# First weight pair of the gate/up phase: hand-ordered instruction stream on TensorE, VectorE and ScalarE, with finer interleaving of the activation-block builder

A Trainium2 kernel in Tile, reviewed for correctness before it was run.

## The reference

~~~python
import math
import jax, jax.numpy as jnp
from jax import lax
import numpy as np
D_MODEL = 1024
BATCH = 1
SEQ = 1024
DEPTH = 1
CHUNK = 64
MIX_W = D_MODEL
FOX_W = MIX_W // 2
LRU_W = MIX_W - FOX_W
FOX_HEADS = 8
FOX_HD = FOX_W // FOX_HEADS
LRU_BLOCKS = 8
LRU_BW = LRU_W // LRU_BLOCKS
LRU_C = 8.0
CONV_K = 4
D_FF = 4 * D_MODEL
Q_BLOCK = 128
LN_EPS = 1e-5
DN_ALPHA = (2.0 * DEPTH) ** 0.25
DN_BETA = (8.0 * DEPTH) ** -0.25
Q_OFF = 0
K_OFF = Q_OFF + FOX_W
V_OFF = K_OFF + FOX_W
LX_OFF = V_OFF + FOX_W
LG_OFF = LX_OFF + LRU_W
FG_OFF = LG_OFF + LRU_W
IN_COLS = FG_OFF + FOX_HEADS
kernel_name = "fox_rglru_macaron_deepnorm_block"
def layer_norm(x, g, b):
    xf = x.astype(jnp.float32)
    mu = jnp.mean(xf, axis=-1, keepdims=True)
    var = jnp.mean(jnp.square(xf - mu), axis=-1, keepdims=True)
    y = (xf - mu) * lax.rsqrt(var + LN_EPS) * g.astype(jnp.float32) + b.astype(jnp.float32)
    return y.astype(x.dtype)
def swiglu(x, w_gate, w_up, w_down):
    return (jax.nn.silu(x @ w_gate) * (x @ w_up)) @ w_down
def forgetting_attention(q, k, v, fg_logit):
    seq = q.shape[1]
    scale = 1.0 / math.sqrt(FOX_HD)
    cum = jnp.cumsum(jax.nn.log_sigmoid(fg_logit.astype(jnp.float32)), axis=1)
    cum = cum.transpose(0, 2, 1)
    qh = q.transpose(0, 2, 1, 3)
    kh = k.transpose(0, 2, 1, 3)
    vh = v.transpose(0, 2, 1, 3)
    outs = []
    for i in range(seq // Q_BLOCK):
        q0, q1 = i * Q_BLOCK, (i + 1) * Q_BLOCK
        s = jnp.einsum('bhqd,bhkd->bhqk', qh[:, :, q0:q1], kh[:, :, :q1],
                       preferred_element_type=jnp.float32) * scale
        s = s + cum[:, :, q0:q1, None] - cum[:, :, None, :q1]
        mask = jnp.arange(q0, q1)[:, None] >= jnp.arange(q1)[None, :]
        s = jnp.where(mask, s, -1e30)
        p = jax.nn.softmax(s, axis=-1).astype(vh.dtype)
        outs.append(jnp.einsum('bhqk,bhkd->bqhd', p, vh[:, :, :q1]))
    return jnp.concatenate(outs, axis=1)
def causal_depthwise_conv(u, w, b):
    y = lax.conv_general_dilated(u, w[:, None, :], window_strides=(1,), padding=[(CONV_K - 1, 0)],
                                 dimension_numbers=('NWC', 'WIO', 'NWC'),
                                 feature_group_count=u.shape[-1])
    return y + b
def _lin_rec_combine(c1, c2):
    a1, b1 = c1
    a2, b2 = c2
    return a1 * a2, a2 * b1 + b2
def rg_lru(u, wa, ba, wx, bx, lam):
    bsz, seq, width = u.shape
    ub = u.reshape(bsz, seq, LRU_BLOCKS, LRU_BW)
    r = jax.nn.sigmoid(jnp.einsum('bshi,hij->bshj', ub, wa) + ba).reshape(bsz, seq, width)
    gi = jax.nn.sigmoid(jnp.einsum('bshi,hij->bshj', ub, wx) + bx).reshape(bsz, seq, width)
    log_a = -LRU_C * r.astype(jnp.float32) * jax.nn.softplus(-lam.astype(jnp.float32))
    a = jnp.exp(log_a)
    bterm = jnp.sqrt(-jnp.expm1(2.0 * log_a)) * (gi * u).astype(jnp.float32)
    _, h = lax.associative_scan(_lin_rec_combine, (a, bterm), axis=1)
    return h.astype(u.dtype)
def setup_inputs(seed: int = 0) -> dict:
    key = jax.random.key(seed)
    ks = iter(jax.random.split(key, 32))
    f32 = jnp.float32
    def nrm(shape, scale):
        return jax.random.normal(next(ks), shape, f32) * scale
    d_in, d_ff = D_MODEL ** -0.5, D_FF ** -0.5
    x = jax.random.normal(next(ks), (BATCH, SEQ, D_MODEL), f32)
    w_in = nrm((DEPTH, D_MODEL, IN_COLS), d_in)
    w_in = w_in.at[:, :, V_OFF:V_OFF + FOX_W].multiply(DN_BETA)
    a0 = jax.random.uniform(next(ks), (DEPTH, LRU_W), f32, 0.9, 0.999)
    p = a0 ** (1.0 / LRU_C)
    lru_lambda = jnp.log(p) - jnp.log1p(-p)
    return {
        "x": x,
        "ffn1_w_gate": nrm((DEPTH, D_MODEL, D_FF), d_in),
        "ffn1_w_up": nrm((DEPTH, D_MODEL, D_FF), d_in),
        "ffn1_w_down": nrm((DEPTH, D_FF, D_MODEL), d_ff * DN_BETA),
        "ln1_g": 1.0 + nrm((DEPTH, D_MODEL), 0.02),
        "ln1_b": nrm((DEPTH, D_MODEL), 0.02),
        "w_in": w_in,
        "b_forget": 3.0 + nrm((DEPTH, FOX_HEADS), 0.1),
        "conv_w": nrm((DEPTH, CONV_K, LRU_W), CONV_K ** -0.5),
        "conv_b": nrm((DEPTH, LRU_W), 0.02),
        "rg_wa": nrm((DEPTH, LRU_BLOCKS, LRU_BW, LRU_BW), LRU_BW ** -0.5),
        "rg_ba": nrm((DEPTH, LRU_BLOCKS, LRU_BW), 0.02),
        "rg_wx": nrm((DEPTH, LRU_BLOCKS, LRU_BW, LRU_BW), LRU_BW ** -0.5),
        "rg_bx": nrm((DEPTH, LRU_BLOCKS, LRU_BW), 0.02),
        "lru_lambda": lru_lambda,
        "w_out": nrm((DEPTH, MIX_W, D_MODEL), (MIX_W ** -0.5) * DN_BETA),
        "ln2_g": 1.0 + nrm((DEPTH, D_MODEL), 0.02),
        "ln2_b": nrm((DEPTH, D_MODEL), 0.02),
        "ffn2_w_gate": nrm((DEPTH, D_MODEL, D_FF), d_in),
        "ffn2_w_up": nrm((DEPTH, D_MODEL, D_FF), d_in),
        "ffn2_w_down": nrm((DEPTH, D_FF, D_MODEL), d_ff * DN_BETA),
        "ln3_g": 1.0 + nrm((DEPTH, D_MODEL), 0.02),
        "ln3_b": nrm((DEPTH, D_MODEL), 0.02),
    }
def reference(x, ffn1_w_gate, ffn1_w_up, ffn1_w_down, ln1_g, ln1_b, w_in, b_forget,
              conv_w, conv_b, rg_wa, rg_ba, rg_wx, rg_bx, lru_lambda, w_out,
              ln2_g, ln2_b, ffn2_w_gate, ffn2_w_up, ffn2_w_down, ln3_g, ln3_b):
    bsz, seq, _ = x.shape
    for l in range(DEPTH):
        x = layer_norm(DN_ALPHA * x + 0.5 * swiglu(x, ffn1_w_gate[l], ffn1_w_up[l], ffn1_w_down[l]),
                       ln1_g[l], ln1_b[l])
        z = x @ w_in[l]
        q = z[..., Q_OFF:Q_OFF + FOX_W].reshape(bsz, seq, FOX_HEADS, FOX_HD)
        k = z[..., K_OFF:K_OFF + FOX_W].reshape(bsz, seq, FOX_HEADS, FOX_HD)
        v = z[..., V_OFF:V_OFF + FOX_W].reshape(bsz, seq, FOX_HEADS, FOX_HD)
        fg = z[..., FG_OFF:FG_OFF + FOX_HEADS] + b_forget[l]
        fox = forgetting_attention(q, k, v, fg).reshape(bsz, seq, FOX_W)
        u = causal_depthwise_conv(z[..., LX_OFF:LX_OFF + LRU_W], conv_w[l], conv_b[l])
        rec = rg_lru(u, rg_wa[l], rg_ba[l], rg_wx[l], rg_bx[l], lru_lambda[l])
        lru = jax.nn.gelu(z[..., LG_OFF:LG_OFF + LRU_W]) * rec
        mix = jnp.concatenate([fox, lru], axis=-1) @ w_out[l]
        x = layer_norm(DN_ALPHA * x + mix, ln2_g[l], ln2_b[l])
        x = layer_norm(DN_ALPHA * x + 0.5 * swiglu(x, ffn2_w_gate[l], ffn2_w_up[l], ffn2_w_down[l]),
                       ln3_g[l], ln3_b[l])
    return x
_drawn_inputs = setup_inputs
def setup_inputs(seed=0):
    import zlib
    import numpy as np
    out = dict(_drawn_inputs(seed))
    spreads = {}
    factors = {'ln1_g': 2.671,
     'b_forget': 64.0,
     'rg_ba': 30.05,
     'rg_bx': 28.697,
     'ln2_g': 2.831,
     'ln2_b': 2.847,
     'ln3_g': 7.538,
     'ln3_b': 7.769}
    for name, (base, spread) in spreads.items():
        noise = np.random.default_rng([zlib.crc32(name.encode()), seed]).standard_normal(out[name].shape)
        drawn = base * np.exp(spread * noise) if base else spread * noise
        out[name] = __import__('jax').numpy.asarray(drawn.astype(out[name].dtype))
    for name, factor in factors.items():
        out[name] = (out[name] * factor).astype(out[name].dtype)
    return out
~~~

## The kernel before

This version passed the check below.

Parts that the change does not touch are left out, as marked.

~~~python
import math
from contextlib import ExitStack, contextmanager
import concourse.bass as bass
import concourse.tile as tile
from concourse import mybir
from concourse._compat import with_exitstack
from concourse.masks import make_identity
F32 = mybir.dt.float32
F32R = mybir.dt.float32r
I32 = mybir.dt.int32
AF = mybir.ActivationFunctionType
ALU = mybir.AluOpType
PSUM = bass.MemoryType.PSUM
DRAM = bass.MemoryType.DRAM
P = 128
D = 1024
T = 1024
FF = 4096
KT = D // P
NT = T // P
H = 512
FOX = 512
HEADS = 8
Q_OFF, K_OFF, V_OFF, LX_OFF, LG_OFF, FG_OFF = 0, 512, 1024, 1536, 2048, 2560
ALPHA = 2.0 ** 0.25
EPS = 1e-5
VW = 256 + 2 * HEADS
PRODUCTS = {
    1: (4, ("11", "22", ALU.add), ((0, 0, 1), (1, 1, 1))),
    2: (5, ("11", None, None), ((1, 0, 1), (1, 1, -1))),
    3: (0, ("12", "22", ALU.subtract), ((0, 1, 1), (1, 1, 1))),
    4: (3, ("21", "11", ALU.subtract), ((0, 0, 1), (1, 0, 1))),
    5: (6, ("22", None, None), ((0, 0, -1), (0, 1, 1))),
    6: (1, ("11", "12", ALU.add), ((1, 1, 1),)),
    7: (2, ("21", "22", ALU.add), ((0, 0, 1),)),
}
GELU_C = math.sqrt(2.0 / math.pi)
LINE = 64
EDGE = 40
def f32(ap):
    return ap.bitcast(F32)
class Block:
    def __init__(self, ctx, tc):
        self.tc, self.nc, self.ctx = tc, tc.nc, ctx
        self.n = 0
        self.A, self.xT = {}, {}
        def pool(name, bufs=1, **kw):
            return ctx.enter_context(tc.tile_pool(name=name, bufs=bufs, **kw))
        self.edge = pool("edge", side="right")
        self.edge.tile([P, EDGE], F32, name="edge")
        self.const = pool("const")
# ... lines 52 to 56 left out
        self.ident = self.const.tile([P, P], F32, name="ident")
        make_identity(nc, self.ident)
        self.eps = self.const.tile([P, 1], F32, name="eps")
        nc.vector.memset(self.eps, EPS)
    @contextmanager
    def pool(self, name, bufs=1, **kw):
        with self.tc.tile_pool(name=self.nm(name), bufs=bufs, reuse_waits="tile", **kw) as p:
            yield p
    @contextmanager
    def banks(self):
        with self.pool("bank", 6, space=PSUM) as ps, self.pool("sum", 2, space=PSUM) as xs:
            self.sum_bank = lambda: xs.tile([P, H], F32, tag="x", name=self.nm("x"))
            yield lambda: ps.tile([P, H], F32, tag="b", name=self.nm("b"))
    def fetch(self, dst, src):
        if self.fetched is None:
            self.fetched = self.nc.sync.dma_start(dst, src)
        else:
            with self.tc.issue_after(self.fetched.ins):
                self.fetched = self.nc.sync.dma_start(dst, src)
    def row(self):
        return self.rowp.tile([P, D], F32, tag="row", name=self.nm("row"))
# ... lines 78 to 83 left out
    def scale_acc(self, i):
        self.nc.scalar.activation(self.acc[i], self.acc[i], AF.Copy, scale=ALPHA)
    @contextmanager
    def psum(self):
        with self.pool("psS", 2, space=PSUM) as self.psS, self.pool("psA", 4, space=PSUM) as self.psA:
            yield
    def nm(self, s):
        self.n += 1
        return f"{s}_{self.n}"
    def s_tile(self):
        return self.psS.tile([P, 2, H], F32, tag="s", name=self.nm("s"))
# ... lines 95 to 97 left out
    def a_tile(self):
        return self.psA.tile([P, H], F32, tag="a", name=self.nm("a"))
    def raw(self, shape):
        return self.rawp.tile(shape, F32, tag="raw", name=self.nm("raw"))
    def split(self, src, shape, pool, tag):
        nc = self.nc
        hi = pool.tile(shape, F32R, tag=tag, name=self.nm("hi"))
        lo = pool.tile(shape, F32R, tag=tag, name=self.nm("lo"))
# ... lines 106 to 108 left out
    def split_ws(self, src, k):
        hi, lo = (self.wsp.tile([P, 4 * VW], F32R, tag="ws", name=self.nm("w"))[:, 0:D].rearrange("p (k c) -> p k c", k=k) for _ in range(2))
        self.nc.scalar.copy(hi, src)
        self.nc.vector.tensor_tensor(lo, src, f32(hi), ALU.subtract)
        return hi, lo
    def mm3(self, out, lhs, rhs, first, last, goes_on=False):
        mm = self.nc.tensor.matmul
        (ah, al), (bh, bl) = lhs, rhs
        mm(out, ah, bh, start=first, stop=False, skip_group_check=goes_on)
        mm(out, ah, bl, start=False, stop=False, skip_group_check=goes_on)
        return mm(out, al, bh, start=False, stop=last, skip_group_check=goes_on)
    def open_xT(self, pool, half):
        self.xT[half] = [[pool.tile([P, 4, H], F32R, tag=f"w{2 * n + l}", name=self.nm("xT")) for l in range(2)] for n in range(2)]
    def x_parts(self, half, k):
        return tuple(t[:, k % 4, :] for t in self.xT[half][k // 4])
    def to_xT(self, i, in_s):
        nc = self.nc
        cols = slice((i % 4) * P, (i % 4 + 1) * P)
        bank = self.s_banks() if in_s else self.a_tile
        for half in range(2):
            xh, xl = (t[:, :, cols] for t in self.xT[i // 4][half])
            pt = self.transposed(self.acc[i], half, bank)
            nc.scalar.copy(xh, pt)
            self.mark = nc.vector.tensor_tensor(xl, pt, f32(xh), ALU.subtract)
        self.scale_acc(i)
    def load_gb(self, g, b, gb):
        for t, v in zip(gb, (g, b)):
            self.fetch(t, bass.AP(tensor=v.tensor, offset=v.offset, ap=[[0, P], [1, D]]))
        self.nc.gpsimd.tensor_scalar(gb[0], gb[0], -1.0, 1.0, op0=ALU.mult, op1=ALU.mult)
        self.gb = gb
    def layer_norm(self, i):
        nc, v, gb = self.nc, self.nc.vector, self.gb
        a = self.acc[i]
        st = self.small.tile([P, 2, 6], F32, tag="st", name=self.nm("st"))
        for j in range(2):
            v.bn_stats(st[:, j, :], a[:, j * H:(j + 1) * H])
        s = self.small.tile([P, 8], F32, tag="ln", name=self.nm("ln"))
# ... lines 146 to 165 left out
    def open_blocks(self, pool, names):
        for n in names:
            t = tuple(pool.tile([P, KT if n == "1" else 4, H], F32R, name=self.nm("A" + n)) for _ in range(2))
            if n == "1":
                self.A["11"] = tuple(v[:, 0:4, :] for v in t)
                self.A["12"] = tuple(v[:, 4:KT, :] for v in t)
            else:
                self.A[n] = t
    def transposed(self, rows, half, bank):
        pt = bank()
        for k in range(4):
            c = (4 * half + k) * P
            self.nc.tensor.transpose(pt[:, k * P:(k + 1) * P], rows[:, c:c + P], self.ident)
        return pt.rearrange("p (k t) -> p k t", t=P)
    def block_parts(self, name, j, src):
        hi, lo = (t[:, :, j * P:(j + 1) * P] for t in self.A[name])
        self.nc.scalar.copy(hi, src)
        self.nc.vector.tensor_tensor(lo, src, f32(hi), ALU.subtract)
    def block_1(self, j, half, rows, bank):
        self.block_parts(("11", "12")[half], j, self.transposed(rows, half, bank))
    def blocks_2(self, rows, bank, t21, s):
        nc, v = self.nc, self.nc.vector
        r1, r2 = rows[0:4], rows[4:NT]
        for j in range(4):
            nc.scalar.copy(t21[j], self.transposed(r2[j], 0, bank))
            a22 = self.transposed(r2[j], 1, bank)
            v.tensor_tensor(s[j], a22, t21[j], ALU.add)
            self.block_parts("s1", j, s[j])
            self.block_parts("22", j, a22)
        yield
        a11 = []
        for j in range(4):
            a11.append(self.transposed(r1[j], 0, bank))
            v.tensor_tensor(s[j], s[j], a11[j], ALU.subtract)
            self.block_parts("s2", j, s[j])
            yield
        for j in range(4):
            v.tensor_tensor(t21[j], a11[j], t21[j], ALU.subtract)
            self.block_parts("s3", j, t21[j])
            yield
        for j in range(4):
            a12 = self.transposed(r1[j], 1, bank)
            v.tensor_tensor(s[j], a12, s[j], ALU.subtract)
            self.block_parts("s4", j, s[j])
            yield
    def gu_views(self, *ws):
        return [w.rearrange("(k p) f -> p k f", p=P) for w in ws]
    def first_raws(self, *ws):
        raws = [self.raw([P, KT, 2 * P]) for _ in ws]
        def load(half):
            ks = slice(4 * half, 4 * half + 4)
            for r, w in zip(raws, self.gu_views(*ws)):
                self.nc.sync.dma_start(r[:, ks, :], w[:, ks, 0:2 * P])
        return raws, load
    def gate_up(self, wg, wu, h_d, rows, bank, tp, wsp, raws, later=(), aside=None):
        nc, v = self.nc, self.nc.vector
        A = self.A
        def block(dt=F32):
            return wsp.tile([P, 4, P], dt, tag="ws", name=self.nm("ws"))
        def two_blocks():
            return block(F32R), block(F32R)
        def parts(src, to=None):
            hi, lo = to or two_blocks()
            nc.scalar.copy(hi, src)
            v.tensor_tensor(lo, src, f32(hi), ALU.subtract)
            return hi, lo
        def less(x, y):
            t = tp.tile([P, 4, P], F32, tag="t", name=self.nm("t"))
# ... lines 234 to 237 left out
        def weights(pair, view, w):
# ... lines 239 to 242 left out
            w["21"] = parts(b21)
            t1 = less(b12, b11)
            t2 = less(b22, t1)
            w["t2"] = parts(t2)
            w["t1"] = parts(t1)
            w["t3"] = parts(less(b22, b12))
            w["22"] = parts(b22)
            w["t4"] = parts(less(b21, t2))
        def first_pair(gate, up):
            both = gate, up
            b = [quarters(r) for r in raws]
            homes = {n: [two_blocks() for _ in both] for n in ("11", "21")}
            t21, s = ([block() for _ in range(4)] for _ in range(2))
            blocks = self.blocks_2(rows, bank, t21, s)
            t = {}
            def fill(m, n, src):
                k = both.index(m)
                m.w[n] = parts(src, homes[n][k] if n in homes else None)
            for m, q in zip(both, b):
                fill(m, "11", q[0])
            gate.one()
            up.one()
            for m, q in zip(both, b):
                t["1", m] = less(q[1], q[0])
                fill(m, "t1", t["1", m])
            if later:
                with self.tc.issue_after(up.mark.ins):
                    later[0]()
            for m, q in zip(both, b):
                fill(m, "21", q[2])
            if later:
                gate.two()
                up.two()
            for m, q in zip(both, b):
                t["2", m] = less(q[3], t["1", m])
            next(blocks)
            if later:
                later[1]()
            else:
                gate.two()
                up.two()
            for m in both:
                m.five()
                next(blocks)
                next(blocks)
            for m, q in zip(both, b):
                fill(m, "t4", less(q[2], t["2", m]))
                m.four_alone()
                if m is gate:
                    for _ in range(4):
                        next(blocks)
            for m in both:
                fill(m, "t2", t["2", m])
                m.six_five()
                next(blocks)
                next(blocks)
            for m, q in zip(both, b):
                fill(m, "t3", less(q[3], q[1]))
                m.seven_four()
            for m, q in zip(both, b):
                fill(m, "22", q[3])
                m.three_alone()
        class Matrix:
            def __init__(m, rows, s1, u, s5):
                m.w, m.s1, m.u, m.s5 = {}, s1, u, s5
                m.c = [r[:, k * H:(k + 1) * H] for k in range(2) for r in rows]
            def product(m, n, a, x=None):
                new = x is None
                if new:
                    x = bank()
                for k in range(4):
                    self.mm3(x, tuple(t[:, k, :] for t in m.w[n]), tuple(t[:, k, :] for t in A[a]), new and k == 0, k == 3, not new)
                return x
            def one(m):
                m.sum = self.sum_bank()
                for k in range(4):
                    m.mark = self.mm3(m.sum, tuple(t[:, k, :] for t in m.w["11"]), tuple(t[:, k, :] for t in A["11"]), k == 0, k == 3)
                nc.scalar.copy(m.s1, m.sum)
            def two(m):
                v.tensor_tensor(m.c[0], m.product("21", "12"), m.s1, ALU.add)
            def six(m):
                nc.scalar.copy(m.u, m.product("t2", "s2", m.sum))
            def five(m):
                m.z = m.product("t1", "s1")
                nc.scalar.copy(m.s5, m.z)
            def seven(m):
                v.tensor_tensor(m.c[3], m.product("t3", "s3", m.sum), m.s5, ALU.add)
            def three(m):
                v.tensor_tensor(m.c[1], m.product("22", "s4", m.z), m.u, ALU.add)
            def four(m):
                nc.scalar.copy(m.c[2], m.product("t4", "22", m.sum))
            def four_alone(m):
                nc.scalar.copy(m.c[2], m.product("t4", "22"))
            def six_five(m):
                m.six()
                v.tensor_tensor(m.c[1], m.u, m.s5, ALU.add)
            def seven_four(m):
                m.seven()
                v.tensor_tensor(m.c[2], m.c[2], m.sum, ALU.add)
            def three_alone(m):
                v.tensor_tensor(m.c[1], m.product("22", "s4"), m.c[1], ALU.add)
        def silu(g):
            for t in g:
                nc.scalar.activation(t, t, AF.Silu)
        def halves(r):
            return r[:, 0:H], r[:, H:]
        pending = None
        for pair in range(FF // P // 2):
            if pair == 0:
                g0, h0, first, fifth, uu, g1, h1, u = (self.row() for _ in range(8))
                homes = list(zip(halves(first), halves(uu), halves(fifth)))
                gate, up = Matrix((g0, g1), *homes[0]), Matrix((h0, h1), *homes[1])
            else:
                g0, g1, uu, h0, h1, u = (self.row() for _ in range(6))
                gate, up = (Matrix(r, r[1][:, 0:H], x, r[0][:, H:]) for r, x in zip(((g0, g1), (h0, h1)), halves(uu)))
            def finish(pair=pair, g=(g0, g1), h=(h0, h1), u=u):
                for x, y in zip(h, g):
                    v.tensor_tensor(x, x, y, ALU.mult)
                (a11, a21), (a12, a22) = (halves(x) for x in h)
                s5 = g[0][:, 0:H]
                v.tensor_tensor(u[:, 0:H], a11, a22, ALU.add)
                v.tensor_tensor(u[:, H:], a21, a22, ALU.add)
                v.tensor_tensor(s5, a11, a12, ALU.add)
                v.tensor_tensor(a21, a21, a11, ALU.subtract)
                v.tensor_tensor(a12, a12, a22, ALU.subtract)
                d = h_d[pair // 4][:, pair % 4].rearrange("r p t -> p r t")
                for n, t in enumerate((*h, u)):
                    nc.gpsimd.dma_start(d[:, 2 * n:2 * n + 2], t.rearrange("p (r t) -> p r t", r=2))
                return nc.gpsimd.dma_start(d[:, 6], s5)
            def end(pair=pair, finish=finish):
                store = finish()
                if aside is not None and pair == 2:
                    with self.tc.issue_after(store.ins):
                        aside()
            if pair == 0:
                first_pair(gate, up)
                silu((g0, g1))
                end()
                continue
            for m, view in zip((gate, up), self.gu_views(wg, wu)):
                weights(pair, view, m.w)
            for m in (gate, up):
                m.one()
                if pending:
                    pending()
                for step in ("two", "six", "five", "seven", "three"):
                    getattr(m, step)()
                def pending(m=m, gate=gate, g=(g0, g1), end=end, last=pair == FF // P // 2 - 1):
                    m.four()
                    if m is gate:
                        silu(g)
                    elif not last:
                        end()
        pending()
        return finish
    def down_ffn(self, wd, h_d, ln, order, vp, wp, finish, src, hooks, tail, after=None):
        nc, v = self.nc, self.nc.vector
        NQ, last = FF // P // 8, len(order) - 1
        wd_v = wd.rearrange("(q two p) d -> two p q d", two=2, p=P)
        with self.pool("dn_gb") as gp, self.pool("dn_b") as bp, self.pool("dn_t", 2) as tp:
            places = {"11": bp, "22": vp, "21": wp, "12": wp}
            blocks, raws, banks = {}, {}, {}
            self.fetched = None
            def load(slot):
                if slot >= NQ * len(order):
                    return
                n, q = divmod(slot, NQ)
                idx, (b, c, _), _ = PRODUCTS[order[n]]
                raws[slot] = self.raw([P, 4, H])
                self.fetch(raws[slot], h_d[q][idx].rearrange("f p t -> p f t"))
                for name in (b, c):
                    if name and (name, q) not in blocks:
                        t = blocks[name, q] = places[name].tile([P, 4, H], F32, tag=f"w{q}", name=self.nm("wd"))
                        j = int(name[1]) - 1
                        self.fetch(t, wd_v[int(name[0]) - 1][:, 4 * q:4 * q + 4, j * H:(j + 1) * H])
            def parts(src, home):
                if home:
                    t = home[0].tile([P, 4, H], F32R, tag=home[1], name=self.nm("ws"))
                    hi, lo = t[:, 0:2, :], t[:, 2:4, :]
                else:
                    hi, lo = (self.wsp.tile([P, 4 * VW], F32R, tag="ws", name=self.nm("ws"))[:, 0:2 * H]
                              .rearrange("p (k c) -> p k c", k=2) for _ in range(2))
                nc.scalar.copy(hi, src)
                self.mark = v.tensor_tensor(lo, src, f32(hi), ALU.subtract)
                return [(hi[:, k, :], lo[:, k, :]) for k in range(2)]
            def operands(n, f):
                q, j = divmod(f, 4)
                k = (f - 4 * NQ + tail) // 2 if n == last else -1
                homes = [(p, f"w{k}") if 0 <= k < 4 else None for p in (vp, wp)]
                b, c, op = PRODUCTS[order[n]][1]
                x = parts(raws[NQ * n + q][:, j:j + 2, :], homes[0])
                y = blocks[b, q][:, j:j + 2, :]
                if c:
                    t = tp.tile([P, 2, H], F32, tag="t", name=self.nm("t"))
                    v.tensor_tensor(t, y, blocks[c, q][:, j:j + 2, :], op)
                    y = t
                return list(zip(x, parts(y, homes[1])))
            def product(n, f, t, x, y):
                self.mm3(banks[n][t], tuple(p[:, t * P:(t + 1) * P] for p in x), y, f == 0, f == 4 * NQ - 1)
            def add(n, t, m, j, sign):
                a = self.acc[4 * m + t][:, j * H:(j + 1) * H]
                v.scalar_tensor_tensor(a, banks[n][t], 0.5 * sign, a, op0=ALU.mult, op1=ALU.add)
            def adds(n, t):
                return [lambda c=c: add(n, t, *c) for c in PRODUCTS[order[n]][2]]
            def norm(i):
                self.layer_norm(i)
            def rest():
                with self.tc.issue_after(self.mark.ins):
                    finish()
            def open_gb():
                self.load_gb(*ln, [gp.tile([P, D], F32, name=self.nm("gb")) for _ in range(2)])
            tasks = {(0, 3): [rest], (1, 0): [lambda: self.open_acc(src, 0)], (2, 0): [lambda: self.open_acc(src, 1)], (3, 8): [open_gb]}
            for n in range(last):
                for t in range(4):
                    tasks[n + 1, (9 if n < 2 else 2) + t] = adds(n, t)
            for (n, f), g in hooks(norm).items():
                tasks.setdefault((n, f), []).extend(g)
            for slot in range(2):
                load(slot)
            for n in range(len(order)):
                if n % 2 == 0:
                    banks[n] = [self.a_tile() for _ in range(4)]
                else:
                    s = [self.s_tile() for _ in range(2)]
                    banks[n] = [s[t // 2][:, t % 2, :] for t in range(4)]
                held = []
                for f in range(4 * NQ):
                    if f % 2 == 0:
                        two = operands(n, f)
                    held.append((f, *two[f % 2]))
                    if n < last or f < 4 * NQ - tail:
                        for t in range(4):
                            product(n, f, t, *held[-1][1:])
                        held = []
                    for g in tasks.get((n, f), []):
# ... lines 478 to 490 left out
    def log1p_exp_neg_abs(self, pool, x, shape):
        nc = self.nc
        e, z, z2, s = (pool.tile(shape, F32, name=self.nm("lp")) for _ in range(4))
# ... lines 494 to 505 left out
    def mixer_consts(self, conv_w, conv_b, wa, ba, wx, bx, lam, b_forget, w_in):
        nc, c = self.nc, self.const
        self.cw = c.tile([P, 4, 4], F32, name="cw")
# ... lines 509 to 511 left out
        for nme, v in (("cb", conv_b), ("hba", ba.rearrange("b j -> (b j)")), ("hbx", bx.rearrange("b j -> (b j)")), ("lam", lam)):
            t = c.tile([P, 4], F32, name=nme)
# ... lines 514 to 518 left out
        self.sp2 = c.tile([P, 4], F32, name="sp2")
        self.spm4 = c.tile([P, 4], F32, name="spm4")
# ... lines 521 to 526 left out
        self.gate_raw = c.tile([P, 2, P], F32, name="gate_raw")
        nc.gpsimd.memset(self.gate_raw, 0.0)
        self.bf = c.tile([P, HEADS], F32, name="bf")
        nc.gpsimd.dma_start(self.bf, bass.AP(tensor=b_forget.tensor, offset=b_forget.offset, ap=[[0, P], [1, HEADS]]))
        wr = c.tile([P, KT, HEADS], F32, name="wfr")
        nc.gpsimd.dma_start(wr, w_in.rearrange("(k p) f -> p k f", p=P)[:, :, FG_OFF:FG_OFF + HEADS])
        self.fgz = c.tile([P, HEADS, NT], F32, name="fgz")
        self.wf = wr
        self.tri = c.tile([P, P], F32, name="tri")
        self.ones = c.tile([P, P], F32, name="ones")
        nc.gpsimd.memset(self.ones, 1.0)
        nc.gpsimd.affine_select(self.tri, self.ones, pattern=[[1, P]], compare_op=ALU.is_ge, fill=0.0, base=0, channel_multiplier=-1)
    def gate_w(self, c, tp):
        raw = self.gate_raw
        for n, src in enumerate(self.gate_src):
# ... lines 542 to 544 left out
    def lru(self, c, half, s, tp, mix, state, between):
        nc, v = self.nc, self.nc.vector
        def tmp(tag, shape=(P, H), dt=F32):
            return tp.tile(list(shape), dt, tag=tag, name=self.nm(tag))
        zx = tp.tile([P, H + LINE], F32, tag="zx", name=self.nm("zx"))[:, 0:H + 3]
# ... lines 550 to 554 left out
        if half == 0:
            state["z"] = self.small.tile([P, 3], F32, tag="zc", name=self.nm("zc"))
# ... lines 557 to 590 left out
        if half == 0:
            state["h"] = self.small.tile([P, 1], F32, tag="hc", name=self.nm("hc"))
# ... lines 593 to 597 left out
    def forget(self):
# ... lines 599 to 615 left out
        self.cum_d = self.dram.tile([HEADS, T], F32, name="cum_d")
# ... lines 617 to 622 left out
    def mixer_in(self, w_in, lw, qw, later):
        nc = self.nc
        wv = w_in.rearrange("(k p) f -> p k f", p=P)
        self.q_d, self.k_d = (self.dram.tile([HEADS // 2, 2, P, T], F32, name=f"{n}_d") for n in "qk")
        self.v_d = self.dram.tile([HEADS, T, P], F32, name="v_d")
        self.mix_lru = []
        with self.tc.tile_pool(name="lru_t", bufs=1, reuse_waits="tile") as tp, \
                self.tc.tile_pool(name="lru_g", bufs=4, reuse_waits="tile") as gp, \
                self.tc.tile_pool(name="ev", bufs=3, reuse_waits="tile") as ev:
# ... lines 632 to 638 left out
            def qk_half(c, half):
# ... lines 640 to 646 left out
                for n, (scale, dst) in enumerate(zip((-0.125, 1.0), (self.q_d, self.k_d))):
                    hl = [ev.tile([P, H], F32R, tag="ev", name=self.nm("ev")) for _ in range(2)]
# ... lines 649 to 652 left out
            def v_tile(i):
# ... lines 654 to 666 left out
                hl = ev.tile([P, 4, 2, 64], F32R, tag="ev", name=self.nm("evv"))
# ... lines 668 to 674 left out
            for c in range(4):
                mix = tuple(self.hp.tile([P, T], F32R, tag="h", name=self.nm("mix")) for _ in range(2))
# ... lines 677 to 693 left out
                for g in range(2):
                    ks = slice(4 * g, 4 * g + 4)
                    hi, lo = (self.wsp.tile([P, 4, VW], F32R, tag="ws", name=self.nm("wv")) for _ in range(2))
# ... lines 697 to 715 left out
    def attention(self, w_out, mixp, ln, normed):
# ... lines 717 to 719 left out
        with self.pool("att_p", 3) as pp, self.pool("att_t", 1) as tp, self.pool("att_pt", 6) as ptp, self.pool("att_qk", 2, side="right") as qkp:
            def load(h):
                cum = qkp.tile([P, T], F32, tag="cum", name=self.nm("cum"))
                q, kh, kl = (qkp.tile([P, T], F32R, tag=t, name=self.nm(t)) for t in ("q", "kh", "kl"))
                vt = qkp.tile([P, NT, P], F32R, tag="v", name=self.nm("v"))
# ... lines 725 to 734 left out
            def probs(h, i):
# ... lines 736 to 745 left out
                p = pp.tile([P, T], F32, tag="p", name=self.nm("p"))
                nc.gpsimd.affine_select(cum[:, ts], cum[:, ts], pattern=[[-1, P]], compare_op=ALU.is_ge, fill=1e30, base=0, channel_multiplier=1)
                m = self.small.tile([P, 4], F32, tag="m", name=self.nm("m"))
# ... lines 749 to 753 left out
            def to_pT(h, i, p):
                if i % 2:
                    pts[h, i // 2] = [tuple(ptp.tile([P, 4, 256], F32R, tag="pt", name=self.nm("pt")) for _ in range(2))
# ... lines 757 to 767 left out
            def values(h, qt):
# ... lines 769 to 779 left out
                nc.scalar.copy(t[rows, cols], pv[rest, 0:256])
                v.tensor_tensor(t[rows, cols], t[rows, cols], pv[rows, 0:256], ALU.add)
                if b:
                    hi, lo = (x[:, cols] for x in mixes[h // 2])
# ... lines 784 to 789 left out
            mix_d = [self.dram.tile([2, P, T], F32, name=f"mix{c}_d") for c in range(3)]
# ... lines 791 to 794 left out
            MIXES = 46, 48, 52
            fill = [(i, d) for i in range(NT) for d in range(2)]
            AHEAD = 3
            heads[0] = load(0)
            def out_tile():
                i, d = tiles.pop(0)
                self.down_tile(i, list(zip(mix + [mixes[3]], w_fox)), 1.0, (d,))
                if d:
                    self.layer_norm(i)
                    normed(i)
            for n in range(len(units) + AHEAD + 1):
                if n < len(units):
# ... lines 807 to 809 left out
                    if i == NT - 1:
                        if h % 2 == 0:
                            outs[h // 2] = tp.tile([P, T], F32, tag="o", name=self.nm("o"))
                        else:
                            mixes[h // 2] = tuple(mixp.tile([P, T], F32R, tag="h", name=self.nm("mix")) for _ in range(2))
# ... lines 815 to 817 left out
                if 0 <= n - AHEAD - 1 < len(units):
                    h, i = units[n - AHEAD - 1]
                    if i % 2 == 0:
                        values(h, i // 2)
                        if h == HEADS - 1:
                            tiles += [(i + 1, 0), (i + 1, 1), (i, 0), (i, 1)]
                if fill and (n < 2 or n % 8 in (2, 3, 4)):
                    i, d = fill.pop(0)
                    self.down_tile(i, lru_tiles, 1.0, (d,))
                if 45 <= n < 53 and n % 2:
                    w_fox.append(next(w_steps))
                if n in MIXES:
                    mix.append(tuple(self.hp.tile([P, T], F32R, tag="h", name=self.nm("mix")) for _ in range(2)))
                    for l in range(2):
                        nc.sync.dma_start(f32(mix[-1][l]), mix_d[len(mix) - 1][l])
                    if len(mix) == 3:
                        self.load_gb(*ln, [self.hp.tile([P, T], F32, tag="h", name=self.nm("gb")) for _ in range(2)])
# ... lines 835 to 838 left out
def kernel_body(
    ctx: ExitStack,
    tc: tile.TileContext,
    x, ffn1_w_gate, ffn1_w_up, ffn1_w_down, ln1_g, ln1_b, w_in, b_forget, conv_w, conv_b,
    rg_wa, rg_ba, rg_wx, rg_bx, lru_lambda, w_out, ln2_g, ln2_b,
    ffn2_w_gate, ffn2_w_up, ffn2_w_down, ln3_g, ln3_b,
    out,
):
# ... lines 847 to 849 left out
    h_d = [[blk.dram.tile([7, 4, P, H], F32, name=f"h{n}{q}_d") for q in range(4)] for n in range(2)]
    x2_d = blk.dram.tile([T, D], F32, name="x2_d")
    REST = ("s1", "s2", "s4", "s3")
    with blk.pool("xl", side="right") as xl, blk.pool("x1") as x1, blk.pool("gu_t", 4) as tp, blk.pool("x22") as x22, \
            blk.pool("gu_ws", 16) as wsp, blk.banks() as bank, ExitStack() as inner:
        blk.open_blocks(x1, ("1",))
        blk.open_blocks(x22, ("22",))
        blk.open_blocks(xl, ("s3", "s1", "s2"))
        rows = [blk.row() for _ in range(4)]
        x2 = inner.enter_context(ExitStack())
        xp = x2.enter_context(blk.pool("x2", 4, side="right"))
        rows += [xp.tile([P, D], F32, tag="x2", name=blk.nm("x2")) for _ in range(4)]
        def open_s4():
            x2.close()
            blk.open_blocks(inner.enter_context(blk.pool("s4", side="right")), ("s4",))
        raws, load = blk.first_raws(ffn1_w_gate[0], ffn1_w_up[0])
        warm = bank()
        for _ in range(12):
            nc.tensor.transpose(warm[:, 0:P], blk.ident, blk.ident)
        for half in range(2):
            for i in range(4):
                nc.sync.dma_start(rows[i][:, half * H:(half + 1) * H], xf[i * P:(i + 1) * P, half * H:(half + 1) * H])
            load(half)
        for i in range(4, NT):
            nc.sync.dma_start(rows[i], xf[i * P:(i + 1) * P, :])
        def block_1(half):
            for j in range(4):
                blk.block_1(j, half, rows[j], bank)
        block_1(0)
        finish = blk.gate_up(ffn1_w_gate[0], ffn1_w_up[0], h_d[0], rows, bank, tp, wsp, raws, (lambda: block_1(1), open_s4), lambda: blk.mixer_consts(
            conv_w[0], conv_b[0], rg_wa[0], rg_ba[0], rg_wx[0], rg_bx[0], lru_lambda[0], b_forget[0], w_in[0]))
    with blk.psum():
        left = ExitStack()
        blk.wsp = left.enter_context(blk.pool("mx_ws", 8))
        with blk.pool("dn_v", side="right") as vp, blk.pool("dn_w", side="right") as wp:
            first = []
            def hooks(norm):
                def xT(i, in_s):
                    return lambda: blk.to_xT(i, in_s)
                def lru_columns():
                    first.append(blk.columns(w_in[0], LX_OFF, LG_OFF))
                n = [lambda i=i: norm(i) for i in range(4)]
                return {
                    (5, 0): [lambda: blk.open_xT(vp, 0)], (5, 7): [n[0]], (5, 11): [n[1], xT(0, False)], (5, 15): [xT(1, False)],
                    (6, 3): [n[2]], (6, 7): [n[3], xT(2, True)], (6, 11): [xT(3, True)], (6, 13): [lru_columns],
                }
            blk.down_ffn(ffn1_w_down[0], h_d[0], (ln1_g[0], ln1_b[0]), (5, 1, 4, 7, 3, 6, 2), vp, wp, finish, xf, hooks, 0)
            blk.open_xT(wp, 1)
            first.append(blk.columns(w_in[0], Q_OFF, K_OFF))
            blk.hp = left.enter_context(blk.pool("mx", 8))
            blk.mixer_in(w_in[0], *first, [lambda i=i: blk.to_xT(i, False) for i in range(4, NT)])
        mp = left.enter_context(blk.pool("mxp", 2))
        blk.fetched = None
        tiles, out_tile = blk.attention(w_out[0], mp, (ln2_g[0], ln2_b[0]),
                      lambda i: nc.gpsimd.dma_start(x2_d[(i + 4) % NT * P:((i + 4) % NT + 1) * P, :], blk.acc[i]))
        rows = blk.acc[4:] + blk.acc[:4]
        right = ExitStack()
        xr = right.enter_context(blk.pool("xr", side="right"))
        wsp = right.enter_context(blk.pool("gu_ws", 16, side="right"))
        blk.open_blocks(xr, ("22", "1"))
        for j in range(4):
            bank = blk.s_banks()
            for half in range(2):
                blk.block_1(j, half, rows[j], bank)
            if tiles:
                out_tile()
        while tiles:
            out_tile()
        left.close()
    with blk.pool("xl") as xl, blk.pool("gu_t", 4) as tp, blk.banks() as bank:
        blk.open_blocks(xl, REST)
        raws, load = blk.first_raws(ffn2_w_gate[0], ffn2_w_up[0])
        load(0)
        load(1)
        finish = blk.gate_up(ffn2_w_gate[0], ffn2_w_up[0], h_d[1], rows, bank, tp, wsp, raws)
    right.close()
    with blk.psum(), blk.pool("dn_ws", 10) as blk.wsp, blk.pool("dn_v", side="right") as vp, blk.pool("dn_w", side="right") as wp:
        def store(i):
            t = (i + 4) % NT
            nc.sync.dma_start(out[0, t * P:(t + 1) * P, :], blk.acc[i])
        def hooks(norm):
            n = [lambda i=i: (norm(i), store(i)) for i in range(4)]
            return {(5, 7): [n[0]], (5, 13): [n[1]], (7, 0): [n[2]], (7, 1): [n[3]]}
        blk.down_ffn(ffn2_w_down[0], h_d[1], (ln3_g[0], ln3_b[0]), (5, 1, 4, 7, 3, 6, 2), vp, wp, finish, x2_d, hooks, 10, store)
_INS = ['x', 'ffn1_w_gate', 'ffn1_w_up', 'ffn1_w_down', 'ln1_g', 'ln1_b', 'w_in', 'b_forget', 'conv_w', 'conv_b',
        'rg_wa', 'rg_ba', 'rg_wx', 'rg_bx', 'lru_lambda', 'w_out', 'ln2_g', 'ln2_b',
        'ffn2_w_gate', 'ffn2_w_up', 'ffn2_w_down', 'ln3_g', 'ln3_b']
_OUTS = [((1, T, D), 'float32')]
def kernel(**inputs):
    import numpy as _np
    import concourse.bacc as _bacc
    import concourse.tile as _tile
    from concourse import mybir as _mybir
    from concourse.bass_utils import run_bass_kernel_spmd as _run
    nc = _bacc.Bacc("TRN2", target_bir_lowering=False, num_devices=1)
    arrays, args = {}, []
    for name in _INS:
        a = _np.ascontiguousarray(inputs[name])
        arrays[f"in_{name}_dram"] = a
        args.append(nc.dram_tensor(f"in_{name}_dram", a.shape, _mybir.dt.from_np(a.dtype), kind="ExternalInput").ap())
    for i, (shape, dtype) in enumerate(_OUTS):
        dt = _mybir.dt.from_np(_np.dtype(dtype))
        args.append(nc.dram_tensor(f"out_{i}_dram", shape, dt, kind="ExternalOutput").ap())
    with _tile.TileContext(nc) as tc:
        kernel_body(tc, *args)
    r = _run(nc, [arrays], core_ids=[0])
    return r.results[0]["out_0_dram"]
~~~

## The change

The first pair of the first FFN's gate/up phase runs while its activation blocks are still being transposed and combined, so its order decides how early TensorE becomes busy. The change fixes that order by hand with `manual_schedule` on PE, DVE and Activation. It splits `blocks_2` into sixteen single-row steps and threads them between the seven Winograd products of the gate and up matrices. The second FFN calls the same code without the manual order, and later pairs are unchanged.

~~~diff
--- before.py
+++ after.py
@@ -1,6 +1,6 @@
 import math
-from contextlib import ExitStack, contextmanager
+from contextlib import ExitStack, contextmanager, nullcontext
 import concourse.bass as bass
 import concourse.tile as tile
 from concourse import mybir
 from concourse._compat import with_exitstack
@@ -35,8 +35,9 @@
     7: (2, ("21", "22", ALU.add), ((0, 0, 1),)),
 }
 GELU_C = math.sqrt(2.0 / math.pi)
 LINE = 64
+ENGINES = {mybir.EngineType.PE, mybir.EngineType.DVE, mybir.EngineType.Activation}
 EDGE = 40
 def f32(ap):
     return ap.bitcast(F32)
 class Block:
@@ -185,15 +186,17 @@
         self.block_parts(("11", "12")[half], j, self.transposed(rows, half, bank))
     def blocks_2(self, rows, bank, t21, s):
         nc, v = self.nc, self.nc.vector
         r1, r2 = rows[0:4], rows[4:NT]
+        a22 = []
         for j in range(4):
             nc.scalar.copy(t21[j], self.transposed(r2[j], 0, bank))
-            a22 = self.transposed(r2[j], 1, bank)
-            v.tensor_tensor(s[j], a22, t21[j], ALU.add)
+            a22.append(self.transposed(r2[j], 1, bank))
+            v.tensor_tensor(s[j], a22[j], t21[j], ALU.add)
             self.block_parts("s1", j, s[j])
-            self.block_parts("22", j, a22)
-        yield
+            for k in ((0,), (1,), (), (2, 3))[j]:
+                self.block_parts("22", k, a22[k])
+            yield
         a11 = []
         for j in range(4):
             a11.append(self.transposed(r1[j], 0, bank))
             v.tensor_tensor(s[j], s[j], a11[j], ALU.subtract)
@@ -257,60 +260,69 @@
             t = {}
             def fill(m, n, src):
                 k = both.index(m)
                 m.w[n] = parts(src, homes[n][k] if n in homes else None)
+            def steps(n):
+                for _ in range(n):
+                    next(blocks)
+            if later:
+                later[0](0)
             for m, q in zip(both, b):
                 fill(m, "11", q[0])
             gate.one()
+            for m, q in zip(both, b):
+                t["1", m] = less(q[1], q[0])
+            if later:
+                later[0](1)
             up.one()
             for m, q in zip(both, b):
-                t["1", m] = less(q[1], q[0])
                 fill(m, "t1", t["1", m])
-            if later:
-                with self.tc.issue_after(up.mark.ins):
-                    later[0]()
+                fill(m, "21", q[2])
             for m, q in zip(both, b):
-                fill(m, "21", q[2])
+                t["2", m] = less(q[3], t["1", m])
             if later:
                 gate.two()
+                steps(1)
                 up.two()
-            for m, q in zip(both, b):
-                t["2", m] = less(q[3], t["1", m])
-            next(blocks)
-            if later:
+                steps(3)
                 later[1]()
             else:
+                steps(4)
                 gate.two()
                 up.two()
-            for m in both:
-                m.five()
-                next(blocks)
-                next(blocks)
-            for m, q in zip(both, b):
-                fill(m, "t4", less(q[2], t["2", m]))
-                m.four_alone()
-                if m is gate:
-                    for _ in range(4):
-                        next(blocks)
-            for m in both:
-                fill(m, "t2", t["2", m])
-                m.six_five()
-                next(blocks)
-                next(blocks)
-            for m, q in zip(both, b):
-                fill(m, "t3", less(q[3], q[1]))
-                m.seven_four()
+            x = bank()
+            steps(2)
+            gate.five(x)
+            fill(gate, "t4", less(b[0][2], t["2", gate]))
+            x = bank()
+            steps(2)
+            up.five(x)
+            fill(up, "t4", less(b[1][2], t["2", up]))
+            gate.four_alone()
+            fill(gate, "t2", t["2", gate])
+            steps(2)
+            up.four_alone()
+            gate.six_five()
+            fill(up, "t2", t["2", up])
+            steps(2)
+            up.six_five()
+            fill(gate, "t3", less(b[0][3], b[0][1]))
+            fill(up, "t3", less(b[1][3], b[1][1]))
+            steps(2)
+            gate.seven_four()
+            steps(2)
             for m, q in zip(both, b):
                 fill(m, "22", q[3])
+            up.seven_four()
+            for m in both:
                 m.three_alone()
         class Matrix:
             def __init__(m, rows, s1, u, s5):
                 m.w, m.s1, m.u, m.s5 = {}, s1, u, s5
                 m.c = [r[:, k * H:(k + 1) * H] for k in range(2) for r in rows]
-            def product(m, n, a, x=None):
-                new = x is None
-                if new:
-                    x = bank()
+            def product(m, n, a, x=None, new=False):
+                if x is None:
+                    x, new = bank(), True
                 for k in range(4):
                     self.mm3(x, tuple(t[:, k, :] for t in m.w[n]), tuple(t[:, k, :] for t in A[a]), new and k == 0, k == 3, not new)
                 return x
             def one(m):
@@ -321,10 +333,10 @@
             def two(m):
                 v.tensor_tensor(m.c[0], m.product("21", "12"), m.s1, ALU.add)
             def six(m):
                 nc.scalar.copy(m.u, m.product("t2", "s2", m.sum))
-            def five(m):
-                m.z = m.product("t1", "s1")
+            def five(m, x=None):
+                m.z = m.product("t1", "s1", x, x is not None)
                 nc.scalar.copy(m.s5, m.z)
             def seven(m):
                 v.tensor_tensor(m.c[3], m.product("t3", "s3", m.sum), m.s5, ALU.add)
             def three(m):
@@ -374,9 +386,10 @@
                 if aside is not None and pair == 2:
                     with self.tc.issue_after(store.ins):
                         aside()
             if pair == 0:
-                first_pair(gate, up)
+                with self.tc.manual_schedule(engines=ENGINES) if later else nullcontext():
+                    first_pair(gate, up)
                 silu((g0, g1))
                 end()
                 continue
             for m, view in zip((gate, up), self.gu_views(wg, wu)):
@@ -874,10 +887,9 @@
             nc.sync.dma_start(rows[i], xf[i * P:(i + 1) * P, :])
         def block_1(half):
             for j in range(4):
                 blk.block_1(j, half, rows[j], bank)
-        block_1(0)
-        finish = blk.gate_up(ffn1_w_gate[0], ffn1_w_up[0], h_d[0], rows, bank, tp, wsp, raws, (lambda: block_1(1), open_s4), lambda: blk.mixer_consts(
+        finish = blk.gate_up(ffn1_w_gate[0], ffn1_w_up[0], h_d[0], rows, bank, tp, wsp, raws, (block_1, open_s4), lambda: blk.mixer_consts(
             conv_w[0], conv_b[0], rg_wa[0], rg_ba[0], rg_wx[0], rg_bx[0], lru_lambda[0], b_forget[0], w_in[0]))
     with blk.psum():
         left = ExitStack()
         blk.wsp = left.enter_context(blk.pool("mx_ws", 8))
~~~

## The check

The check is the build for the chip, then a run in the instruction-level simulator with its race detector on. The run must end, and the outputs must be finite and agree with the reference within bounds. The ways it can end:

A. it passes
B. a data race: two accesses to the same memory (SBUF, PSUM or DRAM) that nothing orders, a PSUM bank conflict among them
C. a semaphore race: a wait that different increments can meet, or an increment or clear that is not ordered with a wait and can change what the wait sees
D. deadlock or hang: instructions wait on each other for ever, whether the build finds the cycle, the simulator stops, or the run times out
E. NaN or inf turns up in an output or on the way
F. wrong values: finite, but they differ from the reference by more than the check allows
G. a read of memory that was never written or still holds another tile's data, or an access out of bounds
H. the build refuses the kernel: no space, an operand or instruction that the hardware rules do not allow, or a check of the builder such as low-precision accumulation
I. the chip stops the program with an error

## The review, before the run

**What changes in kind.** Before, ready work could overtake an instruction waiting for a slot. Inside `manual_schedule(engines=ENGINES)` the three engines follow code order. Every first write must therefore find a slot that no later instruction on a blocked engine has to free.

**Generator count.** `blocks_2` now yields 4+4+4+4 = 16 times. The callers take 1+3 (or 4), then six times 2, which is 16. Safe.

**Data order.** All four parts of "22" are written in the first four steps, before `four_alone`. s1 precedes `five`, s2 precedes `six`, s3 precedes `seven` and s4 precedes `three_alone`. Safe.

**PSUM.** The six-bank pool peaks with four `a11` banks plus two product banks. Each earlier product bank is evacuated earlier in code order. Taking `x = bank()` early changes nothing, since the slot comes at the first write. The two sum banks stay with `gate.sum` and `up.sum`. `five(x)` passes `new=True`, so its first matmul starts the group. `six` and `seven` still accumulate onto `m.sum`. The PSUM page's accumulation rule is kept.

**ws tag, 16 slots.** The sequence is 11 (4), t1 and 21 (8), then t21 and s (8). The last four take the "11" slots, freed by both `one()` calls. t4 reuses 21, t2 reuses t1, t3 reuses t4, and 22 reuses t21. Every release is earlier in code. Safe.

**t tag, 4 slots.** t1 and t2 fill it; t4 reuses t1 and t3 reuses t4. Safe.

**x2 to s4.** `rows[4:]` are last read in step 4, before `open_s4`. Safe.

**Row slots: the place that deserves the least trust.** The row pool's size is not shown, so it has to be inferred.
- The second down phase holds `dn_ws` 10 × 4352 B, three 32 KiB weight pools, and 16 KiB of gb and t tiles. That is 158208 B.
- The Trainium skill's SBUF page leaves about 208 KiB (212992 B) per partition.
- Two 8 KiB raws and at least 3.2 KiB of constants must also fit. Nine 4 KiB rows would overflow and eight fit.
- Eight is also what `acc` appears to need.

Walk the first pair with eight slots:
- `rows[0:4]` hold four until the `a12` steps, whose `self.transposed(r1[j], 1, bank)` is their last read.
- `first` (gate.one), `g0` (gate.two), `h0` (up.two) and `fifth` (gate.five) fill the other four.
- `uu`, written in `gate.six`, can take the slot of `first`, which both `two()` calls have finished reading.
- Next, `six_five` runs `v.tensor_tensor(m.c[1], m.u, m.s5, ALU.add)`. For gate, `c[1]` is `g1[:, 0:H]`, the first write of `g1`. Live rows are r1 ×4, g0, h0, fifth and uu: all eight.

So VectorE waits for an r1 row. That needs the `a12` transposes, which TensorE may issue only after `up.six`. `up.six` needs the lo half of `fill(up, "t2", ...)`, a VectorE subtract queued behind the blocked add. ScalarE cannot help: its following s3 copies need VectorE's `t21[2]`. This is a closed cycle.

The old code also wrote `g1` before `a12`, but the scheduler could move the `a12` transposes ahead of `up.six`. With nine rows the new order would survive: `h1` would block only VectorE's add after `up.six`, and TensorE could still reach `a12[0]`.

**Second call.** It uses `nullcontext`, so reordering remains and the row wait resolves as before.

**Numerics.** The products and sums are the same, and only the order of independent work differs. No new unwritten read was found.

The residual doubt is the hidden row count and the exact meaning of the manual order. A cycle over slots would be reported at build.

Chances: A 27, B 3, C 1, D 62, E 1, F 2, G 1, H 3, I 0.
Forecast: D

## The result

The version deadlocked.

~~~text
DeadlockException: Deadlock detected!
Tile raw_125_670 (needed by I-671, InstDMACopy from kernel.py::243) is waiting for a slot of tag 'raw' of pool 'rawp' (bufs=2); all of that tag's slots are held by raw_27_131, raw_28_132.
Tile row_35_167 (needed by I-517, InstTensorTensor from kernel.py::350) is waiting for a slot of tag 'row' of pool 'rowp' (bufs=8); all of that tag's slots are held by row_18_120, row_19_121, row_20_122, row_21_123, row_30_162, row_31_163, row_33_165, row_34_166.
If the tiles on a line above must be live at the same time, raise bufs= for their tag or give some of them another tag.
  line 965, in kernel: with _tile.TileContext(nc) as tc:
~~~

## The repair

A later version passed the same check. Against the failing version:

~~~diff
--- before.py
+++ after.py
@@ -292,33 +292,34 @@
             x = bank()
             steps(2)
             gate.five(x)
             fill(gate, "t4", less(b[0][2], t["2", gate]))
             x = bank()
             steps(2)
             up.five(x)
             fill(up, "t4", less(b[1][2], t["2", up]))
             gate.four_alone()
+            steps(2)
             fill(gate, "t2", t["2", gate])
+            up.four_alone()
             steps(2)
-            up.four_alone()
             gate.six_five()
             fill(up, "t2", t["2", up])
+            homes["22"] = [two_blocks() for _ in both]
+            fill(gate, "t3", less(b[0][3], b[0][1]))
+            up.six_five()
             steps(2)
-            up.six_five()
-            fill(gate, "t3", less(b[0][3], b[0][1]))
             fill(up, "t3", less(b[1][3], b[1][1]))
-            steps(2)
             gate.seven_four()
             steps(2)
+            up.seven_four()
             for m, q in zip(both, b):
                 fill(m, "22", q[3])
-            up.seven_four()
             for m in both:
                 m.three_alone()
         class Matrix:
             def __init__(m, rows, s1, u, s5):
                 m.w, m.s1, m.u, m.s5 = {}, s1, u, s5
                 m.c = [r[:, k * H:(k + 1) * H] for k in range(2) for r in rows]
             def product(m, n, a, x=None, new=False):
                 if x is None:
                     x, new = bank(), True
@@ -341,34 +342,34 @@
                 v.tensor_tensor(m.c[3], m.product("t3", "s3", m.sum), m.s5, ALU.add)
             def three(m):
                 v.tensor_tensor(m.c[1], m.product("22", "s4", m.z), m.u, ALU.add)
             def four(m):
                 nc.scalar.copy(m.c[2], m.product("t4", "22", m.sum))
             def four_alone(m):
                 nc.scalar.copy(m.c[2], m.product("t4", "22"))
             def six_five(m):
                 m.six()
-                v.tensor_tensor(m.c[1], m.u, m.s5, ALU.add)
+                v.tensor_tensor(m.u, m.u, m.s5, ALU.add)
             def seven_four(m):
                 m.seven()
                 v.tensor_tensor(m.c[2], m.c[2], m.sum, ALU.add)
             def three_alone(m):
-                v.tensor_tensor(m.c[1], m.product("22", "s4"), m.c[1], ALU.add)
+                v.tensor_tensor(m.c[1], m.product("22", "s4"), m.u, ALU.add)
         def silu(g):
             for t in g:
                 nc.scalar.activation(t, t, AF.Silu)
         def halves(r):
             return r[:, 0:H], r[:, H:]
         pending = None
         for pair in range(FF // P // 2):
             if pair == 0:
-                g0, h0, first, fifth, uu, g1, h1, u = (self.row() for _ in range(8))
-                homes = list(zip(halves(first), halves(uu), halves(fifth)))
+                g0, h0, first, fifth, g1, h1, u = (self.row() for _ in range(7))
+                homes = list(zip(halves(first), halves(first), halves(fifth)))
                 gate, up = Matrix((g0, g1), *homes[0]), Matrix((h0, h1), *homes[1])
             else:
                 g0, g1, uu, h0, h1, u = (self.row() for _ in range(6))
                 gate, up = (Matrix(r, r[1][:, 0:H], x, r[0][:, H:]) for r, x in zip(((g0, g1), (h0, h1)), halves(uu)))
             def finish(pair=pair, g=(g0, g1), h=(h0, h1), u=u):
                 for x, y in zip(h, g):
                     v.tensor_tensor(x, x, y, ALU.mult)
                 (a11, a21), (a12, a22) = (halves(x) for x in h)
                 s5 = g[0][:, 0:H]
~~~

## Which parts matter

Each of these was run through the same check:

- the repair without its part at lines 301 to 315 (from `fill(gate, "t2", t["2", gate])`) of the failing version: passed the check
- the repair without its part at lines 364 to 365 (from `g0, h0, first, fifth, uu, g1, h1, u = (self.row() for _ in range(8))`) of the failing version: passed the check
- only the part of the repair at lines 350 to 350 (from `v.tensor_tensor(m.c[1], m.u, m.s5, ALU.add)`) of the failing version: read memory that it had not written, or went out of bounds ("RuntimeError: Attempt to read data for sbuf tensor row_35_167 (id: 33) accessed memory that's potentially conflicting with /   - row_18_120 (line 78, id: 18)")
- the repair without its part at lines 355 to 355 (from `v.tensor_tensor(m.c[1], m.product("22", "s4"), m.c[1], ALU.add)`) of the failing version: read memory that it had not written, or went out of bounds ("RuntimeError: Attempt to read data for sbuf tensor row_34_166 (id: 32) accessed memory that's potentially conflicting with /   - row_18_120 (line 78, id: 18)")
- only the part of the repair at lines 301 to 315 (from `fill(gate, "t2", t["2", gate])`) of the failing version: deadlocked, as before
- only the part of the repair at lines 355 to 355 (from `v.tensor_tensor(m.c[1], m.product("22", "s4"), m.c[1], ALU.add)`) of the failing version: deadlocked, as before

## Why

**The waiter.** Line 350 is `v.tensor_tensor(m.c[1], m.u, m.s5, ALU.add)` in `six_five`. Pair 0 draws its rows in the order `g0, h0, first, fifth, uu, g1, h1, u`. The names start at row_30_162, so row_35_167 is `g1`, and I-517 belongs to `gate.six_five()`. Since `m.c[1]` is `g1[:, 0:H]`, this is the first write to `g1` and needs a slot.

**The holders.** The tag has bufs=8. The message lists row_18 to row_21, which are `rows[0:4]`, then row_30 (`g0`), row_31 (`h0`), row_33 (`fifth`) and row_34 (`uu`). `first` is absent. Both `two()` calls had finished reading it, and `uu` took its slot. 4 + 4 = 8.

**Code order.** `rows[0:4]` are last read by `a12 = self.transposed(r1[j], 1, bank)`, which is steps 13 to 16 of `blocks_2`. By `gate.six_five()` the callers have taken 1+3+2+2+2 = 10 steps. The next two are s3 steps. The first `a12` comes only after `up.six_five()` and the t3 fills, so the waiter precedes the read that would free its slot.

**The cycle.**
- With the order of PE, DVE and Activation fixed by `manual_schedule(engines=ENGINES)`, VectorE stops at I-517.
- Behind it on VectorE is the lo half of `fill(up, "t2", t["2", up])`.
- `up.six` needs that half on TensorE.
- The `a12` transposes stand behind `up.six` on TensorE.
- Those transposes must run before any of row_18 to row_21 is freed.

The version before the change also put gate's add ahead of the `a12` steps, but its first two `a12` steps came directly after `gate.six_five()`, ahead of `up.six` in code. It passed, without the fixed order. The change both fixed the order and moved every `a12` step behind `up.six`.

The raw line is a consequence. raw_27_131 and raw_28_132 are pair 0's raws by the name count. They are still needed by the t3 differences and `fill(m, "22", q[3])`, which come after the stuck add.

**The repair.** The in-place add `v.tensor_tensor(m.u, m.u, m.s5, ALU.add)` removes the deadlock. The partial sum stays in `m.u`, so `g1` is first written in `seven_four`. In either order that follows steps 13 and 14, when row_18 has had its last read.

That line alone no longer deadlocks, but `three_alone` still reads `m.c[1]`, now unwritten. The run reports row_35_167 conflicting with row_18_120. Line 355, changed to read `m.u`, is the required partner. Leaving it out fails the same way, with `g1` named row_34_166 because `uu` is gone. On its own it still deadlocks.

Every run that passed has both lines: the sum is the same and only its home changes.

The reordering at lines 301 to 315 is not the cure. Alone it deadlocks, because `gate.six_five()` and `up.six_five()` both still precede the `a12` steps, and the repair passes without it. Dropping `uu` at lines 364 to 365 can also be left out. By count it frees nothing, since `first` then keeps the slot that `uu` would inherit.

**Not settled.** Lines 350 and 355 with neither other part were not run. Neither was the dropping of `uu` alone, a ninth row slot, the new order without `manual_schedule`, or the old order with it.

## On a chip

The build raised `DeadlockException`, so no program was produced for a chip to run. If the same cyclic waits reached the engines they would hang: the Trainium skill's "Debugging Trainium Hangs" gives an unsatisfiable set of dependencies as a cause of kernel hangs. That outcome was not run.

## The review in hindsight

The review was right on both the letter and the mechanism. The deciding step was its walk of the row tag with eight slots: "Live rows are r1 ×4, g0, h0, fifth and uu: all eight." The tool's holder list matches this row for row, including `uu` in the slot that `first` gave up, and the waiter is the add it quoted.

It inferred the slot count from the second down phase's space budget, and the message confirms bufs=8. It then followed the blocked VectorE to the lo half of `fill(up, "t2", ...)`, to `up.six` and to the `a12` transposes, which turns a full pool into a cycle. Its account of the previous version is off: there the first two `a12` steps follow `gate.six_five()` directly in code, already ahead of `up.six`, so the scheduler did not have to move them past it.

It did not walk the raw tag, which the tool lists first. That wait follows from the stuck add and does not change the verdict. Its remark that nine rows would survive was not run.

## What to carry to other kernels

When a change pins the order of several engines, walk every shared tag again: at each first write, count the live tiles and check that the read freeing a slot comes earlier in code or can still issue on an engine that is not blocked. An order that passed with free scheduling may have relied on later work overtaking the wait. Keeping a partial sum in a buffer that is already live can remove the slot demand, but the value it overwrites must have no later reader, and every later reader of the sum must move with it: changing only the writer here led to a read of bytes still owned by another tile.
